# A change to a kernel

A Trainium2 kernel in Tile. Each change is traced through the code before it is run; then its result is given, and at the end why.

## The inputs

From the reference program:

~~~python
D_MODEL = 1024
BATCH = 1
SEQ = 512
DEPTH = 2
PLE_DIM = 256
R_HEADS = 4
R_DK = 64
R_DV = 128
R_CHUNK = 128
ROPE_BASE = 10000.0
M_HEADS = 4
M_DK = 64
M_DV = 128
M_CHUNK = 64
M_CONV = 4
AB_MIX = R_HEADS * R_DV + M_HEADS * M_DV
AB_SIZES = (R_HEADS * R_DK, R_HEADS * R_DK, R_HEADS * R_DV, R_HEADS * R_DV,
            M_HEADS * M_DK, M_HEADS * M_DK, M_HEADS * M_DV, M_HEADS * M_DV,
            M_HEADS, M_HEADS)
AB_COLS = sum(AB_SIZES)
N_HEADS = 16
N_KV_GROUPS = 2
HEAD_DIM = 64
CMP_BLOCK = 32
CMP_STRIDE = 16
CMP_HIDDEN = 256
SLC_BLOCK = 64
N_SELECT = 16
WINDOW = 512
Q_BLOCK = 128
NSA_SIZES = (N_HEADS * HEAD_DIM,) + (N_KV_GROUPS * HEAD_DIM,) * 6 + (N_HEADS * 3,)
NSA_COLS = sum(NSA_SIZES)
D_FF = 2816
FFN_CONV = 3
NEG = -1e30
BIG = 1e30
EPS = 1e-6
kernel_name = 'hybrid_retnet_mlstm_nsa_convffn'
~~~

The reference program's inputs, by name, type and shape:

~~~text
x: float32 [1, 512, 1024]
p: float32 [2, 1, 512, 256]
ab_norm_g: float32 [1, 1024]
ab_w_in: float32 [1, 1024, 3080]
ab_conv_w: float32 [1, 4, 512]
ab_conv_b: float32 [1, 512]
ab_ret_norm_g: float32 [1, 512]
ab_ig_b: float32 [1, 4]
ab_fg_b: float32 [1, 4]
ab_m_norm_g: float32 [1, 512]
ab_w_out: float32 [1, 1024, 1024]
nsa_norm_g: float32 [1, 1024]
nsa_w_in: float32 [1, 1024, 1840]
nsa_q_norm_g: float32 [1, 64]
nsa_k_norm_g: float32 [1, 3, 64]
nsa_cmp_pos_k: float32 [1, 32, 64]
nsa_cmp_pos_v: float32 [1, 32, 64]
nsa_cmp_w1k: float32 [1, 2048, 256]
nsa_cmp_w2k: float32 [1, 256, 64]
nsa_cmp_w1v: float32 [1, 2048, 256]
nsa_cmp_w2v: float32 [1, 256, 64]
nsa_gate_b: float32 [1, 48]
nsa_w_out: float32 [1, 1024, 1024]
ffn_norm_g: float32 [2, 1024]
ffn_w_up: float32 [2, 1024, 5632]
ffn_conv_w: float32 [2, 3, 2816]
ffn_conv_b: float32 [2, 2816]
ffn_w_down: float32 [2, 2816, 1024]
ple_w: float32 [2, 256, 1024]
ple_norm_g: float32 [2, 1024]
ple_gate_norm_g: float32 [2, 1024]
ple_w_gate: float32 [2, 1024, 1024]
~~~

## The kernel

This version passes the check below. Parts that the changes do not touch are left out, as marked.

~~~python
from collections import defaultdict
from contextlib import ExitStack, contextmanager
import numpy as np
import concourse.bass as bass
import concourse.tile as tile
from concourse import mybir
from concourse._compat import with_exitstack
from concourse.masks import make_identity
F32 = mybir.dt.float32
F32R = mybir.dt.float32r
BF16 = mybir.dt.bfloat16
I32 = mybir.dt.int32
AF = mybir.ActivationFunctionType
ALU = mybir.AluOpType
AX = mybir.AxisListType.X
PSUM = bass.MemoryType.PSUM
P = 128
T = 512
NTT = T // P
D = 1024
KD = D // P
FF = 2816
NF = FF // P
PARTS = ((0, 8), (8, 16), (16, 22))
EPS = 1e-6
NEG = -1e30
OFF = (0, 512, 1024, 896)
# ... lines 28 to 33 stand in the diff
BANKS = {"a": 4, "b": 3, "o": 1}
AHEAD = 500
C_AB, C_NSA, C_FFN, C_PLE, C_PLG = 0, 8, 16, 32, 48
C_FCW = 64
C_FCB = C_FCW + 2 * 3 * NF
C_ACW = C_FCB + 2 * NF
C_ACB = C_ACW + 4 * 4
C_IG = C_ACB + 4
C_FG = C_IG + 1
C_NGB = C_FG + 1
C_POS = C_NGB + 1
C_ABG = C_POS + 64
# ... lines 46 to 49 left out
class Trunk:
    def __init__(self, ctx, tc, ins, out):
        self.tc, self.nc, self.I, self.out = tc, tc.nc, ins, out
# ... lines 53 to 57 left out
        self.const = ctx.enter_context(tc.tile_pool(name="const", bufs=1))
        self.wp = ctx.enter_context(tc.tile_pool(name="wp", bufs=3))
        self.yp = ctx.enter_context(tc.tile_pool(name="yp", bufs=28))
        self.scp = ctx.enter_context(tc.tile_pool(name="scp", bufs=6))
        self.tiny = ctx.enter_context(tc.tile_pool(name="tiny", bufs=4))
        self.pp = ctx.enter_context(tc.tile_pool(name="pp", bufs=2, space=PSUM))
        self.ones = self.const.tile([P, P], F32, name="ones")
        nc.gpsimd.memset(self.ones, 1.0)
        self.cols0 = self.const.tile([P, KD], F32, name="cols0")
        self.cols = self.const.tile([P, NCOL], F32, name="cols")
        self.hp = ctx.enter_context(tc.tile_pool(name="hp", bufs=1))
        self.dram = ctx.enter_context(tc.tile_pool(name="dram", bufs=1, space=bass.MemoryType.DRAM))
        self.ep = ctx.enter_context(tc.tile_pool(name="ep", bufs=1))
        self.h = [None] * KD
        self.ident = self.const.tile([P, P], F32, name="ident")
        make_identity(nc, self.ident)
        nc.scalar.activation(self.small(1), self.ones[:, 0:1], AF.Copy)
    def behind(self, *engines):
        traced = self.nc.cur_bb.bb.instructions
        stack = ExitStack()
        for e in engines:
            stack.enter_context(self.tc.issue_after(next(i for i in reversed(traced) if i.engine == e.engine)))
        return stack
    @contextmanager
    def in_source_order(self, *engines):
        traced = self.nc.cur_bb.bb.instructions
        last = traced[-1]
        yield
        begin = next(k for k in reversed(range(len(traced))) if traced[k] is last) + 1
        kinds = [e.engine for e in engines]
        ahead = {}
        for i in traced[begin:]:
# ... lines 90 to 93 left out
    def pair(self, k, dtype):
        return self.hp.tile([P, 2, T], dtype, name=self.nm("hp"), tag=f"hp{k}")
    def fetch(self, src, pairs=range(KD // 2)):
        for k in pairs:
            t = self.pair(k, F32)
            for b in range(2):
                m = 2 * k + b
                self.nc.sync.dma_start(t[:, b], src[m * P : (m + 1) * P])
                self.h[m] = t[:, b]
    def slot(self, k, dtype=F32):
        return self.ep.tile([P, 2, T], dtype, name=self.nm("ep"), tag=f"ep{k}")
    def nm(self, s):
        self.uid += 1
        return f"{s}_{self.uid}"
    def col(self, c, p0=0, p1=P):
        return (self.cols0 if c < KD else self.cols)[p0:p1, c : c + 1]
    def ps(self, tag):
        return self.pp.tile([P, T], F32, name=self.nm("ps"), tag=tag, bufs=BANKS[tag])
# ... lines 112 to 114 left out
    def sc(self):
        return self.scp.tile([P, T], F32, name=self.nm("sc"), tag="sc")
    def y(self):
        return self.yp.tile([P, T], F32R, name=self.nm("y"), tag="y")
    def small(self, n, p=P):
        return self.tiny.tile([p, n], F32, name=self.nm("tiny"), tag=f"t{n}")
    def split(self, hi, lo, src, eng=None):
        self.nc.scalar.activation(hi, src, AF.Copy)
        (eng or self.nc.vector).tensor_tensor(lo, src, hi.bitcast(F32), ALU.subtract)
    def load_late(self, src):
        raw = self.wp.tile([P, 1024], F32, name=self.nm("wr"), tag="wr")
        hi = self.wp.tile([P, 1024], F32R, name=self.nm("wh"), tag="wh")
        lo = self.wp.tile([P, 1024], F32R, name=self.nm("wl"), tag="wl")
        with self.tc.high_priority(offset=AHEAD):
            self.nc.sync.dma_start(raw, src)
        return (hi, lo), lambda: self.nc.scalar.activation(hi, raw, AF.Copy), lambda: self.nc.gpsimd.tensor_tensor(lo, raw, hi.bitcast(F32), ALU.subtract)
    def load(self, src, n=1024, cuts=1):
        nc = self.nc
        eng = {"v": nc.vector, "g": nc.gpsimd}[self.lo_seq[0]]
        self.lo_seq = self.lo_seq[1:] + self.lo_seq[0]
        raw = self.wp.tile([P, 1024], F32, name=self.nm("wr"), tag="wr")
        hi = self.wp.tile([P, 1024], F32R, name=self.nm("wh"), tag="wh")
        lo = self.wp.tile([P, 1024], F32R, name=self.nm("wl"), tag="wl")
        with self.tc.high_priority(offset=AHEAD):
            for c in range(cuts):
                s = slice(n // cuts * c, n // cuts * (c + 1))
                nc.sync.dma_start(raw[:, s], src[:, s])
                self.split(hi[:, s], lo[:, s], raw[:, s], eng)
        return hi, lo
    def mm3(self, out, ah, al, bh, bl, first, last):
        mm = self.nc.tensor.matmul
        mm(out, ah, bh, start=first, stop=False)
        mm(out, ah, bl, start=False, stop=False)
        mm(out, al, bh, start=False, stop=last)
    def packed(self, src):
        raw = self.wp.tile([P, 1024], F32, name=self.nm("wr"), tag="wr")
        w = self.wp.tile([P, 1024], F32R, name=self.nm("wh"), tag="wh").rearrange("p (k c m) -> p k c m", k=KD, c=2)
# ... lines 152 to 185 left out
    def acc_square(self, n, k, src):
# ... lines 187 to 190 left out
        else:
            sq = self.sc()
            nc.scalar.activation(sq, src, AF.Square)
            eng = nc.vector if k == KD - 1 else nc.gpsimd
# ... lines 195 to 201 left out
        hi, lo = self.y(), self.y()
        nc.scalar.activation(hi, self.h[k], AF.Copy, scale=g)
# ... lines 204 to 216 left out
        ps = self.ps("o")
# ... lines 218 to 230 left out
    def ws(self, src, n, w=None, cols=slice(0, T)):
        hi, lo = w or self.load(src)
        ps = self.bank()[:, cols]
# ... lines 234 to 238 left out
        def __init__(self, trunk, src, n, ts=range(NTT)):
# ... lines 240 to 258 left out
    def out_products(self, w, m, oh, ol):
        hi, lo = w
        ps = self.bank()
        for k in range(4):
            s = slice((m % 2) * 512 + k * P, (m % 2) * 512 + (k + 1) * P)
            self.mm3(ps, hi[:, s], lo[:, s], oh[k], ol[k], k == 0, k == 3)
        return ps
    def out_add(self, m, ps):
        self.nc.vector.tensor_tensor(self.h[m], self.h[m], ps, ALU.add)
    def out_proj(self, src, half, oh, ol):
        for m in range(KD):
            self.out_piece(src, half, m, oh, ol)
    def ab_mixer(self):
        nc, I, tc = self.nc, self.I, self.tc
        with ExitStack() as ctx:
# ... lines 274 to 392 left out
            def square(num):
                sq = self.sc()
# ... lines 395 to 436 left out
            def key_columns(gi):
                pt = self.ps("b")
# ... lines 439 to 498 left out
            ss = [ret_probs(b) for b in banks]
# ... lines 500 to 507 left out
            sq = [ret_out(hd, ss[hd], gs[hd]) for hd in range(2)]
# ... lines 509 to 511 left out
            ss = [ret_probs(b) for b in banks]
# ... lines 513 to 518 left out
            sq = [ret_out(2 + x, ss[x], g) for x, g in enumerate((g2, g3))]
# ... lines 520 to 543 left out
            for c in range(2):
                banks = pair_scores(mqk, c, ("a", "a", "b"))
                ss = [lstm_probs(banks[x], es[2 * c + x]) for x in range(2)]
                sums = [key_sums(es[2 * c + x]) for x in range(2)]
# ... lines 548 to 567 left out
            pt = self.ps("b")
# ... lines 569 to 588 left out
    def nsa_mixer(self):
        nc, I, tc = self.nc, self.I, self.tc
        self.keep = self.dram.tile([D, T], F32, name="keep")
        for m in (0, 1, 4, 5):
            nc.sync.dma_start(self.keep[m * P : (m + 1) * P], self.h[m])
        with ExitStack() as ctx:
            np_ = ctx.enter_context(tc.tile_pool(name="nsa", bufs=1))
# ... lines 596 to 620 left out
            def pt_tile(shape):
                return np_.tile(shape, F32R, name=self.nm("pt"), tag="pt1", bufs=4)
# ... lines 623 to 637 left out
            def gate_columns(sg):
                pt = self.ps("b")
# ... lines 640 to 643 left out
            def kv_evac(ps4):
                ss = self.small(16)
                keys = []
                for t in range(NTT):
# ... lines 648 to 654 left out
                    nc.scalar.activation(v[:, :, :, 0:64], pz[:, :, 1], AF.Copy, scale=r)
                    nc.vector.scalar_tensor_tensor(v[:, :, :, 64:128], pz[:, :, 1], r, v[:, :, :, 0:64].bitcast(F32), ALU.mult, ALU.subtract)
                    sq = self.sc()[:, 0:256].rearrange("p (b g d) -> p b g d", b=2, g=2)
                    nc.gpsimd.tensor_tensor(sq, kk, kk, ALU.mult)
                    nc.vector.tensor_reduce(ss[:, 4 * t : 4 * t + 4].rearrange("p (b g) -> p b g", b=2), sq, AX, ALU.add)
                    keys.append(kk)
                nc.vector.tensor_scalar(ss, ss, 1.0 / 64, EPS, ALU.mult, ALU.add)
                r = self.rsqrt(ss, 16)
                for t in range(NTT):
# ... lines 664 to 670 left out
            def key_stack(t, kk):
                st = np_.tile([P, 2, 2, 3, 64], F32R, name=self.nm("st"), tag="p", bufs=2)
                nc.scalar.activation(st[:, :, :, 1], kk, AF.Copy)
                nc.vector.tensor_tensor(st[:, :, :, 2], kk, st[:, :, :, 1].bitcast(F32), ALU.subtract)
                nc.gpsimd.tensor_copy(st[:, :, :, 0], st[:, :, :, 2])
                for a in range(2):
                    pk = self.ps("b")
                    for g in range(2):
                        for b in range(2):
                            src = st[:, b, g, 1 - a : 3 - a].bitcast(F32).rearrange("p a d -> p (a d)")
                            nc.tensor.transpose(pk[:, (2 * g + b) * P : (2 * g + b + 1) * P], src, self.ident)
                    for g in range(2):
                        nc.scalar.activation(kst[a][g][:, :, t * P : (t + 1) * P], pk[:, g * 256 : g * 256 + 256].rearrange("p (b s) -> p b s", b=2), AF.Copy)
            def blocks(which, hT):
                xf = np_.tile([P, 16, 64], F32, name=self.nm("xf"), tag="p", bufs=2)
                xs = [pt_tile([P, 8, 2, 64]) for _ in range(2)]
# ... lines 687 to 689 left out
                for g in range(2):
                    gs = slice(64 * g, 64 * g + 64)
                    for j2 in range(2):
                        for hf in range(2):
                            c0 = C_POS + 32 * which + 16 * j2 + 8 * hf
                            pos = self.cols[gs, c0 : c0 + 8].unsqueeze(2).to_broadcast([64, 8, 31])
                            nc.vector.tensor_tensor(xf[64 * j2 : 64 * j2 + 64, 8 * hf : 8 * hf + 8, 32 * g : 32 * g + 31], view[gs, j2, :, hf : hf + 31], pos, ALU.add)
# ... lines 697 to 699 left out
            def hidden(which, xs):
                ph = self.ps("b")
                for c in range(4):
                    hi, lo = self.load(I["w1"][which, c])
# ... lines 704 to 712 left out
                hid = self.sc()
                nc.scalar.activation(hid[0:64, 0:256], ph[64:128, 0:256], AF.Copy)
                nc.vector.tensor_tensor(hid[0:64, 0:256], hid[0:64, 0:256], ph[0:64, 0:256], ALU.add)
                nc.scalar.activation(hid[0:64, 0:256], hid[0:64, 0:256], AF.Gelu_apprx_tanh)
                return hid
            def hidden_t(hid, times):
                pt = self.ps("b")
                for q in range(2):
                    nc.tensor.transpose(pt[:, 64 * q : 64 * q + 64], hid[0:64, P * q : P * q + P], self.ident[0:64, 0:64])
                hh, hl = [self.y()[:, 0 : P * times].rearrange("p (x r b) -> p x r b", x=4, b=32) for _ in range(2)]
                self.split(hh, hl, pt[:, 0:P].rearrange("p (x b) -> p x b", x=4).unsqueeze(2).to_broadcast([P, 4, times, 32]))
                return hh, hl
            def second(which, hh, hl):
                po = self.ps("o")
                for g in range(1 + which):
                    out = po[:, 64 * g : 64 * g + 64] if which else po[0:64, 0:64]
                    for q in range(2):
                        ws = slice(P * which + 64 * q, P * which + 64 * q + 64)
                        xs = slice(2 * q + g, 2 * q + g + 2 - which)
                        ah, al = [x[:, xs].rearrange("p x r b -> p (x r b)") for x in (hh, hl)]
                        self.mm3(out, ah, al, w2[:, 0, ws], w2[:, 1, ws], q == 0, q == 1)
                return po
            def cmp_keys(po):
                kr = self.sc()
                nc.scalar.activation(kr[0:64, 0:64], po[0:64, 0:64], AF.Copy)
                nc.vector.tensor_tensor(kr[0:64, 64:128], kr[0:64, 0:64], kr[0:64, 0:64], ALU.mult)
                ss = self.small(1)
                nc.vector.tensor_reduce(ss[0:64], kr[0:64, 64:128], AX, ALU.add)
                nc.vector.tensor_scalar(ss[0:64], ss[0:64], 1.0 / 64, EPS, ALU.mult, ALU.add)
                r = self.rsqrt(ss[0:64], 1, 64)
                nc.vector.scalar_tensor_tensor(kr[0:64, 64:128], kr[0:64, 0:64], r, gains[0:64, 1], ALU.mult, ALU.mult)
                st = np_.tile([64, 3, 64], F32R, name="stc")
                nc.scalar.activation(st[:, 1], kr[0:64, 64:128], AF.Copy)
                nc.vector.tensor_tensor(st[:, 2], kr[0:64, 64:128], st[:, 1].bitcast(F32), ALU.subtract)
                nc.vector.tensor_copy(st[:, 0], st[:, 2])
                return st
            def cmp_keys_t(st):
                pk = self.ps("b")
                for a in range(2):
                    src = st[:, 1 - a : 3 - a].bitcast(F32).rearrange("p a d -> p (a d)")
                    nc.tensor.transpose(pk[:, 64 * a : 64 * a + 64], src, self.ident[0:64, 0:64])
                nc.scalar.activation(kc.rearrange("p a n -> p (a n)"), pk[:, 0:P], AF.Copy)
            def cmp_values(po):
                tmp = self.sc()
                for g in range(2):
                    hi, lo = tmp[:, P * g : P * g + 64], tmp[:, P * g + 64 : P * g + P]
                    nc.scalar.activation(hi.bitcast(F32R), po[:, 64 * g : 64 * g + 64], AF.Copy)
                    nc.vector.tensor_tensor(lo, po[:, 64 * g : 64 * g + 64], hi, ALU.subtract)
                    both = tmp[:, P * g : P * g + P].unsqueeze(1).to_broadcast([P, 4, P])
                    nc.vector.tensor_tensor(vc[g], both, rows4.unsqueeze(2).to_broadcast([P, 4, P]), ALU.mult)
            def q_copy(ps, t0):
                both = self.slot(2 + t0 // 2)
                for i in range(2):
# ... lines 766 to 776 stand in the diff
                scale = lambda: nc.vector.tensor_scalar(r, r, 0.125, None, ALU.mult)
# ... lines 778 to 786 stand in the diff
                    for c, st in enumerate(halves):
                        nc.vector.tensor_tensor(st[:, :, 1], z[:, 4 * c : 4 * c + 4], st[:, :, 0].bitcast(F32), ALU.subtract)
                return [lambda: eng.tensor_tensor(z, z, r[:, 8 * t : 8 * t + 8].unsqueeze(2).to_broadcast([P, 8, 64]), ALU.mult), high, low]
            def q_stack_t(sts, hd, tag):
                pk = self.ps(tag)
                for t in range(NTT):
                    nc.tensor.transpose(pk[:, t * P : (t + 1) * P], sts[t][hd % 8 // 4][:, hd % 4].bitcast(F32).rearrange("p a d -> p (a d)"), self.ident)
# ... lines 794 to 800 stand in the diff
                    me.c, me.tag, me.ps, me.e, me.mx, me.sm = c, tag, {}, self.sc(), self.small(16), self.small(16)
                    me.e3 = me.e.rearrange("p (r n) -> p r n", n=32)
                def products(me, jp):
                    ps = me.ps[jp] = self.ps(me.tag).rearrange("p (j h a n) -> p j h a n", j=2, h=4, a=2)
                    g = slice(32 * (me.c // 2), 32 * (me.c // 2) + 32)
                    for jj in range(2):
                        j = 2 * jp + jj
                        for q in range(4):
                            nc.tensor.matmul(ps[:, jj, q], qs[4 * me.c + q][:, j * P : (j + 1) * P], kc[:, :, g], start=True, stop=True)
                def masked(me, jp):
                    js, ps = slice(2 * jp, 2 * jp + 2), me.ps[jp]
                    e4 = me.e.rearrange("p (j h n) -> p j h n", j=4, h=4)[:, js]
                    nc.vector.tensor_tensor(e4, ps[:, :, :, 0], maskc[:, js].unsqueeze(2).to_broadcast([P, 2, 4, 32]), ALU.add)
                    nc.vector.tensor_tensor(e4, e4, ps[:, :, :, 1], ALU.add)
                def maxima(me):
                    nc.vector.tensor_reduce(me.mx, me.e3, AX, ALU.max)
                def shift(me):
                    nc.gpsimd.tensor_tensor(me.e3, me.e3, me.mx.unsqueeze(2).to_broadcast([P, 16, 32]), ALU.subtract)
                def exp(me):
                    nc.scalar.activation(me.e, me.e, AF.Exp)
                def factors(me):
                    nc.vector.tensor_reduce(me.sm, me.e3, AX, ALU.add)
                    nc.vector.reciprocal(me.sm, me.sm)
                    sm3 = me.sm.rearrange("p (j h) -> p j h", j=4)
                    nc.vector.tensor_tensor(sm3, sm3, gate[:, :, 4 * me.c : 4 * me.c + 4, 0], ALU.mult)
                def scaled(me):
                    nc.gpsimd.tensor_tensor(me.e3, me.e3, me.sm.unsqueeze(2).to_broadcast([P, 16, 32]), ALU.mult)
                def turned(me):
                    me.pt = self.ps(me.tag)
                    for j in range(NTT):
                        nc.tensor.transpose(me.pt[:, j * P : (j + 1) * P], me.e[:, j * P : (j + 1) * P], self.ident)
                def high(me):
                    pcs[me.c] = [self.y(), self.y()]
                    nc.scalar.activation(pcs[me.c][0], me.pt, AF.Copy)
                def low(me):
                    nc.vector.tensor_tensor(pcs[me.c][1], me.pt, pcs[me.c][0].bitcast(F32), ALU.subtract)
            parts, unscaled = {}, []
            def scores(hd, j, bs):
                g, nb = hd // 8, len(bs)
                w = (j + 1) * P
                qt, br = qs[hd][:, j * P : w], slice(bs[0], bs[-1] + 1)
                nmx = np_.tile([P, nb], F32, name=self.nm("nmx"), tag=f"sm{nb}", bufs=4)
                if bs[0] == 0:
                    parts[j] = [np_.tile([P, 2], F32, name=self.nm("sm"), tag="sums", bufs=4), []]
                sm, prs = parts[j]
                pr = np_.tile([P, T], F32, name=self.nm("pr"), tag="pr", bufs=6)[:, 0 : nb * w].rearrange("p (b s) -> p b s", b=nb)
# ... lines 847 to 850 left out
                nc.vector.tensor_reduce(nmx, s, AX, ALU.max, negate=True)
                for b in range(nb):
                    nc.scalar.activation(pr[:, b], s[:, b], AF.Exp, bias=nmx[:, b : b + 1], accum_out=sm[:, bs[b] : bs[b] + 1])
                    prs.append(pr[:, b])
                if bs[-1] == 1:
                    unscaled.append((sm, prs, hd, j))
                return pr
            def scale(ended):
                for sm, prs, hd, j in ended:
                    nc.vector.reciprocal(sm, sm)
                    for b in range(2):
# ... lines 862 to 882 stand in the diff
                if hd not in pos:
                    pos[hd] = self.ps("o")
                    ch, cl = pcs[hd // 4]
                    nc.tensor.matmul(pos[hd], vc[g][:, q % 4], ch, start=True, stop=False)
                    nc.tensor.matmul(pos[hd][0:64], vc[g][:, q % 4, 0:64], cl, start=False, stop=False)
                po = pos[hd]
                for b in bs:
                    for i in reversed(range(2 * c + 2)):
                        if i == 2 * c + 1:
                            at, cols = slice(7, 8) if c else slice(2, 3), slice(256 * c + P, 256 * c + 256)
# ... lines 893 to 899 stand in the diff
            def out_copy(hd):
                if hd == 15:
                    part[2] = self.sc()
                    nc.scalar.activation(part[2][0:64], pos[hd][64:128], AF.Copy)
                    return
                whole = self.sc()
                nc.scalar.activation(whole, pos[hd], AF.Copy)
                if hd % 2 == 0:
                    part[0], part[1] = whole, self.sc()
                    nc.sync.dma_start(part[1][0:64], whole[64:128])
                else:
                    nc.sync.dma_start(part[0][64:128], whole[0:64])
                    nc.sync.dma_start(part[1][64:128], whole[64:128])
            def out_parts(hd):
                one, two = part[0], part[1]
                hi, lo = self.y(), self.y()
                outs[hd // 8][0].append(hi)
                outs[hd // 8][1].append(lo)
                if hd == 15:
                    return [
                        lambda: nc.vector.tensor_tensor(one[64:128], pos[hd][0:64], part[2][0:64], ALU.add),
                        lambda: nc.vector.tensor_tensor(one[0:64], one[0:64], two[0:64], ALU.add),
                        lambda: self.split(hi, lo, one),
                    ]
                return [
                    lambda: nc.gpsimd.tensor_tensor(one, one, two, ALU.add),
                    lambda: nc.gpsimd.tensor_copy(hi, one),
                    lambda: nc.gpsimd.tensor_tensor(lo, one, hi.bitcast(F32), ALU.subtract),
                ]
            self.lo_seq = "v"
            w2r = self.sc()
            nc.sync.dma_start(w2r[:, 0:256], I["w2"])
            w2 = np_.tile([P, 2, 256], F32R, name="w2")
            self.split(w2[:, 0], w2[:, 1], w2r[:, 0:256])
            hT, sg = thin()
            kv = self.Tokens(self, I["w_kv"], n)
# ... lines 936 to 941 left out
            q0 = self.Tokens(self, I["w_q"][0], n)
# ... lines 943 to 950 left out
            po = second(0, *hkt)
            st = cmp_keys(po)
            sts = []
            zq = [q_copy(q0.ps[0:2], 0), q_copy(q0.ps[2:4], 2)]
            ss = self.small(32)
            r, root = q_factor(ss)
            steps = [f for t in range(NTT) for f in q_sums(zq, ss, t, nc.vector)] + root
            for f in steps + [f for t in range(NTT) for f in q_norm(zq, r, t, sts, nc.vector)]:
                f()
            hv = hidden(1, xv)
            q1 = self.Tokens(self, I["w_q"][1], n)
            q1.steps(0, 2)
            hvt = hidden_t(hv, 4)
            cmp_keys_t(st)
            q1.steps(2, 3)
            qs, pcs = [], {}
            for hd in range(4):
                q_stack_copy(hd, q_stack_t(sts, hd, "b"))
            q1.steps(3, 4)
            cmp_values(second(1, *hvt))
            part, pts, pos, outs = [None] * 3, {}, {}, [([], []), ([], [])]
            comp = Compressed(0, "b")
            for f in (lambda: comp.products(0), lambda: comp.products(1), lambda: comp.masked(0), lambda: comp.masked(1), comp.maxima, comp.shift):
                f()
            sts1 = []
# ... lines 976 to 1052 stand in the diff
                        out_copy(hd)
                    if 0 <= step - LAG < len(seq):
                        hd, j, bs = seq[step - LAG]
                        lows = probs(hd, j, bs, live.pop(step - LAG))
                        if j % 2 == 0:
                            ready[step + VALUES_LAG].append((hd, j // 2, bs))
                    ended = unscaled[:]
                    unscaled.clear()
                    if step < len(seq):
                        live[step] = scores(*seq[step])
                    scale(ended)
# ... lines 1064 to 1076 stand in the diff
            self.lo_seq = "v"
            self.out_proj(I["w_nso"], 1, *outs[1])
        return emb
    def ffn(self, i, e):
        nc, I, tc = self.nc, self.I, self.tc
        with ExitStack() as ctx:
            fp = ctx.enter_context(tc.tile_pool(name=f"ffn{i}", bufs=1))
            n = self.norm_in(C_FFN + 8 * i)
            gt = {}
            def mm_up(f):
                self.cycle = ("a", "b")
                return self.ws(I["w_up"][i, f], n), self.ws(I["w_up"][i, NF + f], n)
            def act_up(f, pa, pb):
                a = fp.tile([P, T], F32, name=self.nm("a"), tag="a", bufs=3)
                nc.vector.tensor_tensor(a, pa, n.b, ALU.mult)
                c = self.sc()
                cw = C_FCW + 3 * NF * i + 3 * f
                nc.scalar.activation(c, a, AF.Identity, scale=self.col(cw + 2), bias=self.col(C_FCB + NF * i + f))
                nc.vector.scalar_tensor_tensor(c[:, 1:], a[:, 0 : T - 1], self.col(cw + 1), c[:, 1:], ALU.mult, ALU.add)
                nc.vector.scalar_tensor_tensor(c[:, 2:], a[:, 0 : T - 2], self.col(cw), c[:, 2:], ALU.mult, ALU.add)
# ... lines 1097 to 1099 left out
                hi = fp.tile([P, T], F32R, name=self.nm("gh"), tag="g", bufs=22)
                lo = fp.tile([P, T], F32R, name=self.nm("gl"), tag="g", bufs=22)
                self.split(hi, lo, c)
                gt[f] = (hi, lo)
            def down(part):
                f0, f1 = PARTS[part]
                for m in range(KD):
                    hi, lo = self.load(I["w_down"][i, m, :, f0 * P : f1 * P], (f1 - f0) * P)
                    ps = self.bank()
                    for f in range(f0, f1):
                        s = slice((f - f0) * P, (f - f0 + 1) * P)
                        self.mm3(ps, hi[:, s], lo[:, s], gt[f][0], gt[f][1], f == f0, f == f1 - 1)
                    nc.vector.tensor_tensor(self.h[m], self.h[m], ps, ALU.add)
            first = mm_up(0)
            e.back()
            self.norm_scale(n)
            act_up(0, *first)
            part = 0
            for f in range(1, NF):
                act_up(f, *mm_up(f))
                e.later(f - 1)
                if f == PARTS[part][1]:
                    down(part)
                    part += 1
            down(part)
            self.cycle = ("a",)
    class Embed:
        def __init__(self, trunk, i, place, away=None):
            self.k, self.i, self.place, self.away = trunk, i, place, away
            self.n, self.e = Norm(), []
        def step(self, m):
            if m == 0:
# ... lines 1132 to 1145 stand in the diff
            self.k.nc.scalar.activation(e, ps, AF.Copy)
            if self.away is not None:
                self.k.nc.sync.dma_start(self.away[m * P : (m + 1) * P], e)
            self.e.append(e)
        def back(self):
            tr = self.k
            if self.away is not None:
                self.e = [tr.y().bitcast(F32) for _ in range(KD)]
                for m in range(KD):
                    tr.nc.sync.dma_start(self.e[m], self.away[m * P : (m + 1) * P])
        def later(self, i):
            tr = self.k
            if i < KD:
                tr.acc_square(self.n, i, self.e[i])
            elif i == KD:
                tr.norm_scale(self.n)
            elif i <= 2 * KD:
                e = self.e[i - KD - 1]
                tr.nc.gpsimd.tensor_tensor(e, e, self.n.b, ALU.mult)
    def ple_gate(self, i, e, last):
        nc, I = self.nc, self.I
        n = self.norm_in(C_PLG + 8 * i)
        for m in range(KD):
            w = self.load(I["w_plg"][i, m])
            cuts = 2 if last and m == KD - 1 else 1
            for c in range(cuts):
# ... lines 1172 to 1175 left out
                t = self.sc()[:, cs]
# ... lines 1177 to 1179 left out
                nc.vector.tensor_tensor(self.h[m][:, cs], self.h[m][:, cs], t, ALU.add)
                if last:
# ... lines 1182 to 1191 left out
def _blocks(w):
    k, n = w.shape
# ... lines 1194 to 1196 left out
def _thin(w):
    return w.reshape(KD, P, -1).transpose(1, 0, 2).reshape(P, -1)
def _halves(w):
    return w.reshape(2, 4, P, 4, 2, P).transpose(0, 3, 2, 4, 1, 5).reshape(2, 4, P, 1024)
def _rotary():
# ... lines 1202 to 1208 left out
    for idx in range(4):
        for s in range(2):
            dec = np.exp(lg[(idx % 2) * 2 + s] * t) if idx < 2 else 0.125 * np.exp(-lg[(idx % 2) * 2 + s] * t)
# ... lines 1212 to 1215 left out
def _layout(v):
# ... lines 1217 to 1222 left out
    a["cols0"] = cols[:, 0:KD].copy()
# ... lines 1224 to 1234 left out
    for w, name in enumerate(("nsa_cmp_pos_k", "nsa_cmp_pos_v")):
# ... lines 1236 to 1256 left out
    a["w_q"] = np.stack([_rows(w[:, 0:512]), _rows(w[:, 512:1024])])
# ... lines 1258 to 1281 left out
~~~

## The check

Each version is built for the chip and then run in the instruction-level simulator with its race detector on. The run must end, and the outputs must be finite and agree with the reference within bounds. A version can fail by a data race, a semaphore race, a deadlock, NaN or inf, wrong values, a read of memory that it has not written, or a refusal by the build. The simulator fills memory that was never written with NaN and refuses most reads of bytes that still belong to an earlier tile. Tile gives a tile its slot at its first write; tiles of one tag take their slots in the order in which the code first writes them, while other ready work may be reordered; a deadlock over slots is found when the kernel is built.

## Change 1, to the kernel above

~~~diff
--- before.py
+++ after.py
@@ -28,6 +28,7 @@
 SPAN = 1280
 WARM = 10
 LAG, VALUES_LAG, OUT_WAIT = 4, 2, 3
+PACE, SLACK = 1800, 1000
 EMBED_AT = (0, 1, 2, 6, 12, 17, 22, 27)
 OUT_AT = (60, 65, 70, 75, 80, 85, 99, 103)
 UNITS = ((3, (0,)), (3, (1,)), (2, (0,)), (2, (1,)), (1, (0, 1)), (0, (0, 1)))
@@ -766,11 +767,11 @@
                     nc.scalar.activation(both[:, i], ps[i], AF.Copy, scale=n.r[:, t0 + i : t0 + i + 1])
                 return both
             def q_sums(zq, ss, t, eng):
-                z, sq = zq[t // 2][:, t % 2], self.sc()
-                return [
-                    lambda: eng.tensor_tensor(sq, z, z, ALU.mult),
-                    lambda: nc.vector.tensor_reduce(ss[:, 8 * t : 8 * t + 8], sq.rearrange("p (h d) -> p h d", h=8), AX, ALU.add),
-                ]
+                z, sq = zq[t // 2][:, t % 2], []
+                def squares():
+                    sq.append(self.sc())
+                    eng.tensor_tensor(sq[0], z, z, ALU.mult)
+                return [squares, lambda: nc.vector.tensor_reduce(ss[:, 8 * t : 8 * t + 8], sq[0].rearrange("p (h d) -> p h d", h=8), AX, ALU.add)]
             def q_factor(ss):
                 r, root = self.rsqrt_parts(ss, 32)
                 mean = lambda: nc.vector.tensor_scalar(ss, ss, 1.0 / 64, EPS, ALU.mult, ALU.add)
@@ -778,9 +779,10 @@
                 return r, [mean] + root + [scale]
             def q_norm(zq, r, t, sts, eng):
                 z = zq[t // 2][:, t % 2].rearrange("p (h d) -> p h d", h=8)
-                halves = [self.y().rearrange("p (h a d) -> p h a d", h=4, a=2) for _ in range(2)]
+                halves = []
                 sts.append(halves)
                 def high():
+                    halves.extend(self.y().rearrange("p (h a d) -> p h a d", h=4, a=2) for _ in range(2))
                     for c, st in enumerate(halves):
                         nc.scalar.activation(st[:, :, 0], z[:, 4 * c : 4 * c + 4], AF.Copy)
                 def low():
@@ -794,7 +796,10 @@
                 return pk
             def q_stack_copy(hd, pk):
                 q = self.y()
-                nc.scalar.activation(q, pk, AF.Copy)
+                if hd % 2:
+                    nc.vector.tensor_copy(q, pk)
+                else:
+                    nc.scalar.activation(q, pk, AF.Copy)
                 qs.append(q)
             class Compressed:
                 def __init__(me, c, tag):
@@ -862,21 +867,21 @@
                         nc.gpsimd.tensor_scalar(prs[b], prs[b], sm[:, b : b + 1], gate[:, j, hd, 1 + b : 2 + b], ALU.mult, ALU.mult)
             def probs(hd, j, bs, pr):
                 c, w = j // 2, (j + 1) * P
-                for b in bs:
-                    if (hd, c, b) not in pts:
-                        pts[hd, c, b] = [np_.tile([P, 8 if c else 3, P], F32R, name=self.nm("pt"), tag=f"pt{c}", bufs=4) for _ in range(2)]
+                first = bs[0] if c else 0
+                if (hd, c, first) not in pts:
+                    shape = [P, 1, 8, P] if c else [P, 2, 3, P]
+                    tiles = [np_.tile(shape, F32R, name=self.nm("pt"), tag=f"pt{c}", bufs=4 if c else 2) for _ in range(2)]
+                    for b in bs:
+                        pts[hd, c, b] = tiles, 0 if c else b
                 pt = self.ps("b")
                 at = slice(j % 2, j % 2 + 2 * j + 1, 2) if c else slice(j, 2 * j + 1)
-                low = []
                 for n in range(len(bs)):
                     for i in range(j + 1):
                         nc.tensor.transpose(pt[:, n * w + i * P : n * w + (i + 1) * P], pr[:, n, i * P : (i + 1) * P], self.ident)
-                for n, b in enumerate(bs):
-                    hi, lo = [x[:, at] for x in pts[hd, c, b]]
-                    src = pt[:, n * w : (n + 1) * w].rearrange("p (i s) -> p i s", i=j + 1)
-                    nc.scalar.activation(hi, src, AF.Copy)
-                    low.append((lo, src, hi.bitcast(F32)))
-                return low
+                hi, lo = [x[:, :, at] for x in pts[hd, c, bs[0]][0]]
+                src = pt[:, 0 : len(bs) * w].rearrange("p (b i s) -> p b i s", b=len(bs), i=j + 1)
+                nc.scalar.activation(hi, src, AF.Copy)
+                return lo, src, hi.bitcast(F32)
             def values(hd, c, bs):
                 g, q = hd // 8, hd % 8
                 last = c == 0
@@ -893,7 +898,8 @@
                         else:
                             at, cols = slice(2 * i, 2 * i + 2), slice(256 * c, 256 * c + 256)
                         for part in (1, 0):
-                            src = pts[hd, c, b][part][:, at].rearrange("p a s -> p (a s)")
+                            tiles, n = pts[hd, c, b]
+                            src = tiles[part][:, n, at].rearrange("p a s -> p (a s)")
                             m = 64 if part else P
                             nc.tensor.matmul(po[0:m, cols], vv[i][:, b, g, 0:m], src, start=False, stop=last and b == 1 and i == 0 and part == 0)
                 return last
@@ -976,77 +982,98 @@
             zq = [q_copy(q1.ps[0:2], 0), q_copy(q1.ps[2:4], 2)]
             emb = self.Embed(self, 1, lambda m: self.y().bitcast(F32), self.dram.tile([D, T], F32, name="emb"))
             emb.inputs()
-            emb.w = self.load(I["w_ple"][1, 0])
-            todo = defaultdict(list)
-            def then(step, *fs):
-                for i, f in enumerate(fs):
-                    if f is not None:
-                        todo[step + i].append(f)
+            ew = [self.load(I["w_ple"][1, 0])]
+            seq = [(hd, *u) for hd in range(16) for u in UNITS]
+            todo, load = defaultdict(list), {e: defaultdict(int) for e in "TVSG"}
+            for step, (hd, j, bs) in enumerate(seq):
+                n, w = len(bs), len(bs) * (j + 1)
+                load["T"][step] += 110 * w + 60 * n
+                load["V"][step] += 150 + 135 * w
+                load["S"][step] += 350 * n + 107 * w
+                load["T"][step + LAG] += 110 * w
+                load["V"][step + LAG] += 150 + 135 * w
+                load["S"][step + LAG] += 150 + 107 * w
+                if bs[-1] == 1:
+                    load["V"][step + 1] += 150
+                    load["G"][step + 1] += 700 + 214 * (j + 1)
+                if j % 2 == 0:
+                    load["T"][step + LAG + VALUES_LAG] += 920 + 450 * (j == 2 and bs[0] == 0)
+                if j == 0:
+                    load["S"][step + LAG + VALUES_LAG + 1] += 600
+            def fits(e, step, n):
+                late = 0
+                for k in range(step + 12):
+                    late = max(0, late + load[e][k] + n * (k == step) - PACE)
+                    if k >= step and late > SLACK:
+                        return False
+                return True
+            def then(step, *jobs):
+                for e, n, f in jobs:
+                    while not fits(e, step, n):
+                        step += 1
+                    load[e][step] += n
+                    todo[step].append(f)
+                    step += 1
+                return step
             def stack(sts, hd, s0):
                 got = []
-                then(s0, lambda: got.append(q_stack_t(sts, hd, "a")), lambda: q_stack_copy(hd, got[0]))
+                copy = "VS"[hd % 2 == 0], 620, lambda: q_stack_copy(hd, got[0])
+                last = then(s0, ("T", 440, lambda: got.append(q_stack_t(sts, hd, "a"))), copy)
+                assert last <= 6 * hd, ("stack", hd, last)
             def comp_first(c, s0):
-                def begin():
-                    x = got["x"] = Compressed(c, "a")
-                    x.products(0)
-                def second():
-                    got["x"].products(1)
-                    got["x"].masked(0)
-                def third():
-                    got["x"].masked(1)
-                    got["x"].maxima()
                 got = {}
-                then(s0, begin, second, third, lambda: got["x"].shift(), None, lambda: got["x"].exp())
-                comp_last(got, s0 + 6)
-            def comp_last(got, s0):
+                x = lambda name, *a: lambda: getattr(got["x"], name)(*a)
+                last = then(s0, ("T", 530, lambda: (got.update(x=Compressed(c, "a")), got["x"].products(0))))
+                then(last, ("V", 840, x("masked", 0)))
+                last = then(last, ("T", 530, x("products", 1)), ("V", 840, x("masked", 1)))
+                comp_last(got, last, ("V", 680, x("maxima")), ("G", 1050, x("shift")))
+            def comp_last(got, s0, *jobs):
                 x = lambda name: lambda: getattr(got["x"], name)()
-                then(s0, x("factors"), x("scaled"), None, x("turned"), x("high"), x("low"))
+                last = then(s0, *jobs, ("S", 630, x("exp")), ("V", 1100, x("factors")), ("G", 1050, x("scaled")), ("T", 440, x("turned")), ("S", 600, x("high")), ("V", 690, x("low")))
+                return last
             def late(step, src, use):
                 got = []
-                then(max(step - 7, 0), lambda: got.extend(self.load_late(src)), None, lambda: got[1](), lambda: got[2]())
-                then(step, lambda: use(got[0]))
+                todo[max(step - 8, 0)].append(lambda: got.extend(self.load_late(src)))
+                then(max(step - 6, 2), ("S", 1060, lambda: got[1]()), ("G", 1500, lambda: got[2]()))
+                todo[step].append(lambda: use(got[0]))
             def embed(m, s0):
                 got = []
-                then(s0, lambda: got.append(emb.products(m)), lambda: emb.keep(m, got[0]))
+                then(s0, ("T", 1360, lambda: got.append(emb.products(m, ew[m // 4]))), ("S", 600, lambda: emb.keep(m, got[0])))
             def out_first(m, s0):
                 got = []
-                then(s0, lambda: got.append(self.out_products(wo[m // 2], m, *outs[0])), None, lambda: self.out_add(m, got[0]))
+                then(s0, ("T", 2720, lambda: got.append(self.out_products(wo[m // 2], m, *outs[0]))), ("V", 690, lambda: self.out_add(m, got[0])))
             wo = {}
-            then(0, comp.exp)
             comp_last({"x": comp}, 1)
             for i in range(4):
                 stack(sts, 4 + i, 2 + 2 * i)
             comp_first(1, 11)
             ss1 = self.small(32)
             r1, root1 = q_factor(ss1)
+            last = 0
             for t in range(NTT):
-                def sums(t=t):
-                    a, b = q_sums(zq, ss1, t, nc.gpsimd)
-                    a()
-                    then(10 + 2 * t + 2, b)
-                def norm(t=t):
-                    a, b, c = q_norm(zq, r1, t, sts1, nc.gpsimd)
-                    a()
-                    then(24 + 2 * t + 2, b, c)
-                then(10 + 2 * t, sums)
-                then(24 + 2 * t, norm)
-            then(19, lambda: [f() for f in root1[:2]], root1[2], root1[3], lambda: [f() for f in root1[4:]])
+                a, b = q_sums(zq, ss1, t, nc.gpsimd)
+                last = max(last, then(9 + 2 * t, ("G", 1050, a), ("V", 690, b)))
+            for k in (0, 4, 7):
+                last = then(last, ("V", 600, lambda k=k: [f() for f in root1[k : k + (4 if k == 0 else 3)]]))
+            for t in range(NTT):
+                a, b, c = q_norm(zq, r1, t, sts1, nc.gpsimd)
+                ready_at = then(last + 2 * t, ("G", 1050, a), ("S", 800, b), ("V", 800, c))
             for i in range(4):
-                stack(sts1, 8 + i, 34 + 2 * i)
+                stack(sts1, 8 + i, ready_at + 2 * i)
+            comp_first(2, ready_at + 9)
+            for i in range(4):
                 stack(sts1, 12 + i, 52 + 2 * i)
-            comp_first(2, 42)
             comp_first(3, 61)
-            late(EMBED_AT[4], I["w_ple"][1, 1], lambda w: setattr(emb, "w", w))
+            late(EMBED_AT[4], I["w_ple"][1, 1], lambda w: ew.append(w))
             for i in range(4):
                 late(OUT_AT[2 * i], I["w_nso"][0, i], lambda w, i=i: wo.update({i: w}))
             for m in range(KD):
                 embed(m, EMBED_AT[m])
                 out_first(m, OUT_AT[m])
-            then(51, lambda: self.fetch(self.keep, (0, 2)))
-            seq = [(hd, *u) for hd in range(16) for u in UNITS]
+            todo[51].append(lambda: self.fetch(self.keep, (0, 2)))
             live, ready, done = {}, defaultdict(list), []
             with self.in_source_order(nc.tensor, nc.vector, nc.scalar, nc.gpsimd):
-                for step in range(len(seq) + LAG + VALUES_LAG + 8):
+                for step in range(len(seq) + 40):
                     lows, sums = [], done[:]
                     done.clear()
                     for hd in sums:
@@ -1064,13 +1091,13 @@
                     if sums == [15]:
                         for f in out_parts(15):
                             f()
-                    for lo, src, hi in lows:
-                        nc.vector.tensor_tensor(lo, src, hi, ALU.subtract)
+                    if lows:
+                        nc.vector.tensor_tensor(*lows, ALU.subtract)
                     for hd, c, bs in ready.pop(step, ()):
                         if values(hd, c, bs):
                             done.append(hd)
                             if hd % 2 and hd < 15:
-                                then(step + OUT_WAIT, lambda step=step, hd=hd: then(step + OUT_WAIT + 1, *out_parts(hd)))
+                                todo[step + OUT_WAIT].append(lambda step=step, hd=hd: then(step + OUT_WAIT + 1, *zip("GGG", (1290, 620, 1290), out_parts(hd))))
                     for f in todo.pop(step, ()):
                         f()
             assert not todo and not ready
@@ -1132,14 +1159,14 @@
                 self.inputs()
             if m % 4 == 0:
                 self.w = self.k.load(self.k.I["w_ple"][self.i, m // 4])
-            self.keep(m, self.products(m))
+            self.keep(m, self.products(m, self.w))
         def inputs(self):
             self.p = [x.rearrange("p (k t) -> p k t", k=2) for x in self.k.load(self.k.I["pT"][self.i])]
-        def products(self, m):
+        def products(self, m, w):
             ps = self.k.bank()
             for k in range(2):
                 s = slice(((m % 4) * 2 + k) * P, ((m % 4) * 2 + k + 1) * P)
-                self.k.mm3(ps, self.w[0][:, s], self.w[1][:, s], self.p[0][:, k], self.p[1][:, k], k == 0, k == 1)
+                self.k.mm3(ps, w[0][:, s], w[1][:, s], self.p[0][:, k], self.p[1][:, k], k == 0, k == 1)
             return ps
         def keep(self, m, ps):
             e = self.place(m)
~~~

### Trace

1. Hunks, in order.
 - `PACE, SLACK = 1800, 1000`: planner constants.
 - `q_sums`, `q_norm`: the `sc` and `y` tiles are now created when the job runs.
 - `q_stack_copy`: odd heads are copied by VectorE from PSUM.
 - `probs`: tiles become `[P, 1, 8, P]` (`pt1`, 4 bufs) and `[P, 2, 3, P]` (`pt0`, 2 bufs), with one hi copy and one lo subtract per unit.
 - `values`: reads `tiles, n`.
 - Planner: `load`, `fits` and `then` place each job at the first step that fits; `comp_first(2, ready_at + 9)` replaces step 42.
 - Loop: `*lows`, and 40 extra steps. Embed: `products(m, w)`.

2. Do the `probs` tiles agree with `values`? For c=0, `first` is 0; j=1 writes blocks 1:3 and j=0 writes block 0, for both b. `values` reads 2:3 and 0:2 under index b. For c=1, j=3 writes 1,3,5,7 and j=2 writes 0,2,4; the reads are 7, 4:6, 2:4 and 0:2. All are written. `pt0` holds 2 tiles of 6·128 words where it held 4 of 3·128, so its space is equal. The PSUM source is at most 2·256 = 512 columns. `tensor_tensor(*lows, ALU.subtract)` gets (lo, src, hi), with one PSUM input. Closed.

3. Are the deferred tiles bound before use? `squares` appends `sq[0]` before the reduce runs; `high` extends `halves` before `low`, and `sts.append(halves)` keeps order over t. The first eight heads run these lists in order. The odd-head copy reads PSUM on VectorE, which is legal, and writes a 4-byte dtype to SBUF. Closed.

4. The planner decides trace steps, so it is run by hand. The phase is p = step mod 6, from UNITS. Base V by phase: 1395, 1245, 1395, 975, 1530, 1260 (p4, for instance, is 690 score + 690 probs + 150 reciprocal). Base S: 1849, 1249, 1249, 1035, 1706, 1492. Base T: 830, 830, 2200, 1530, 1000, 1700. Base G: 914, 0, 1556, 0, 1342, 1128. The first steps are lighter.

5. `comp_last({"x": comp}, 1)`: exp 1, factors 2, scaled 3, turned 4, high 5, low 6. Head 0 first reads `pcs[0]` at unit index 2 + LAG 4 + VALUES_LAG 2 = step 8. Closed. Stack copies for heads 4 to 7 land at 3, 5, 7, 9, so `qs.append` keeps head order.

6. `comp_first(1, 11)`: products 11 and 12, masked 12 and 13, maxima 14 (backlog 435, 720, 995, within 1000), shift 15, exp 16, factors 17, scaled 18, turned 19, high 20, low 21. Its first reader is at step 32. Closed.

7. `q_sums` for the second half. Squares go to G at 9, 11, 13, 15. The reduces on V:
 - t=0 at 10.
 - t=1: 12 gives 1125, and 15 leads to 1150 at step 17; it goes to 18.
 - t=2 at 19 (backlog 980).
 - t=3: 19, 20, 21 give 1670, 1265, 1130; it goes to 22.
 So `last` = 23. Root groups land at 23, 25 (24 gives 1115) and 26, so `last` = 27.

8. `q_norm`:
 - t=0: G 27, S 28, V 29.
 - t=1: G 29, S 31 (30 gives 1247), V 32.
 - t=2: G 31, S 32 (backlog 945), V 33.
 - t=3: G 33, S 34 (886), V 35.
 `ready_at` = 36. Stacks 8 to 11 have transposes at 36, 38, 40, 42 and copies at 37, 39, 41, 43; the assert limits 48 to 66 hold and `qs` order holds.

9. Do the held `sc` tiles (6 bufs) run out? At step 18 the live ones are `part[0]`, `part[1]`, compressed `e` and three squares, that is six, and `out_copy(1)` asks for a seventh on ScalarE. VectorE's reduce of the t=1 square at 18 sits behind the subtract of step 18, which waits for ScalarE's hi copy behind `out_copy`. However, `e` is freed by `turned` at 19 on TensorE, whose GpSimd input at 18 needs `factors` of 17. That path avoids the blocked copy if enough "a" banks are free; lines 847 to 850 are left out, so the bank count cannot be settled. This stays possible, not certain.

10. `comp_first(2, 45)` is the remaining chain with a moved start.
 - T 530 at 45: 2060, backlog 260; `last` = 46.
 - `masked(0)` at 46: V 1530+840, backlog 570.
 - `products(1)` at 46: T 1530, fits. `masked(1)` at 47: 1260+840, backlog 870.
 - `maxima` at 48: 1395+680 gives 870+275 = 1145 > SLACK, rejected. At 49: backlog 465, then 1925 gives 590, accepted.
 - `shift` at 50: G 2606, backlog 806, accepted. `exp` at 51: S 1665.
 - `factors` at 52: V 2630, backlog 830. `scaled` at 53: G 2178, backlog 378.
 - `turned` at 54: T 1270. `high` at 55: S 1849. `low` at 56: V 2085, accepted.
 Even with no rejection `low` would be at 55; the one rejection moves it to 56.

11. When is `pcs[2]` first read? Head 8 starts at index 48, and its unit (2, (0,)) is index 50. Its `probs` run at 54 and `ready[step + VALUES_LAG]` queues `values(8, 1, (0,))` for 56. There `if hd not in pos` takes `ch, cl = pcs[hd // 4]` and issues `matmul(pos[hd][0:64], vc[g][:, q % 4, 0:64], cl, ...)`. Within a step, `for hd, c, bs in ready.pop(step, ())` comes before `for f in todo.pop(step, ())`. So at step 56 the matmul is written before `low`. `high` at 55 made both `y` tiles but wrote only `pcs[2][0]`.

12. Could anything else write `cl` earlier? Only `low` writes `pcs[me.c][1]`. Jobs planned later (stacks 12 to 15, late, embed, out) cannot move one already placed, and the only assert on placement is in `stack`. Dependency tracking cannot order a read behind a write that the code makes later. The previous version had `low` at 42+11 = 53, before 56. Followed to failure.

13. Remaining places: the `late` load for step 12 puts its hi copy at S 6 (backlog peak 870) and lo at G 7, before its use at 12. `ew` gets its second entry in `todo[12]`, before any embed job that reads it. Closed.

14. Ranking: the read of `pcs[2][1]` before its first write follows from the planner's own numbers on every schedule. The `sc` stall of step 9 is only possible. The forecast is a read of a tile not yet written, by head 8's first compressed-value matmuls.

Verdict before the run: it reads memory that it has not written, or goes out of bounds (chance of passing: 8 in 100).

### Result

The version deadlocked.

~~~text
DeadlockException: Deadlock detected!
Tile wr_1764_8985 (needed by I-8988, InstDMACopy from kernel.py::142) is waiting for a slot of tag 'wr' of pool 'wp' (bufs=3); all of that tag's slots are held by wr_1703_8621, wr_1754_8917, wr_1759_8951.
Tile wh_1704_8622 (needed by I-8680, InstActivation from kernel.py::131) is waiting for a slot of tag 'wh' of pool 'wp' (bufs=3); all of that tag's slots are held by wh_1435_7603, wh_1517_7909, wh_1586_8172.
Tile ps_1737_8749 (needed by I-8750, InstMatmult from kernel.py::880) is waiting for a slot of tag 'b' of pool 'pp' (bufs=3); all of that tag's slots are held by ps_1722_8684, ps_1729_8707, ps_1736_8740.
If the tiles on a line above must be live at the same time, raise bufs= for their tag or give some of them another tag.
  line 1305, in kernel: with tile.TileContext(nc) as tc:
~~~

## Trying a fix

Line 131 is `load_late`'s hi copy; line 880 is the transpose in `probs`. `out_first` asks for T 2720, but `fits` allows 1800 + 1000, so base T may be at most 80. It is at least 830, so every product slides to step 100 or later, while `late` still follows `OUT_AT`. The fourth `wh` copy (wh_1704) then waits for three earlier weights. ScalarE stops, tag `b` stays full, and TensorE cannot reach the products that free `wh`. Products and adds need their fixed steps back; more buffers would only hide the slide. Head 7's third GpSimd part lands at 60, so the first product moves to 61. Separately, `low` of `comp_first(2)` at 56 follows its reader; starting at `ready_at + 8` puts it at 55.

~~~diff
--- before.py
+++ after.py
@@ -31,5 +31,5 @@
 PACE, SLACK = 1800, 1000
 EMBED_AT = (0, 1, 2, 6, 12, 17, 22, 27)
-OUT_AT = (60, 65, 70, 75, 80, 85, 99, 103)
+OUT_AT = (61, 65, 70, 75, 80, 85, 99, 103)
 UNITS = ((3, (0,)), (3, (1,)), (2, (0,)), (2, (1,)), (1, (0, 1)), (0, (0, 1)))
 BANKS = {"a": 4, "b": 3, "o": 1}
@@ -1042,5 +1042,8 @@
             def out_first(m, s0):
                 got = []
-                then(s0, ("T", 2720, lambda: got.append(self.out_products(wo[m // 2], m, *outs[0]))), ("V", 690, lambda: self.out_add(m, got[0])))
+                load["T"][s0] += 2720
+                load["V"][s0 + 2] += 690
+                todo[s0].append(lambda: got.append(self.out_products(wo[m // 2], m, *outs[0])))
+                todo[s0 + 2].append(lambda: self.out_add(m, got[0]))
             wo = {}
             comp_last({"x": comp}, 1)
@@ -1061,5 +1064,5 @@
             for i in range(4):
                 stack(sts1, 8 + i, ready_at + 2 * i)
-            comp_first(2, ready_at + 9)
+            comp_first(2, ready_at + 8)
             for i in range(4):
                 stack(sts1, 12 + i, 52 + 2 * i)
~~~

The first weight is last read at 65, long before the fourth hi copy at 93, so `wh` has a free slot. Weight copies land at 56/57, 68/69, 74/75 and 93/95, before their uses. The copy for head 11 at 43 precedes products at 44, and `low` at 55 precedes the read at 56. Remaining risks are PSUM slots around steps 61 to 63, where compressed products and an output product overlap, and deadlines in left-out lines. Chance of passing: 77 in 100.

The patched version passed the check.

The run confirms that the patched version builds and passes; it was not run on a chip. The patch cures the slot fault but takes the output products and their adds out of the planner's pacing. "It is at least 830" is not true of every step: steps 6 to 95 keep to it, but steps 96 and 97 carry 330, and step 100 carries 0. "Products and adds need their fixed steps back" is too strong: fetches that followed the placed products, or smaller jobs, were not tried. Neither `OUT_AT` 61 nor `ready_at + 8` was tested alone. `late`, `comp_last` and `out_parts` still lack an assert that they finish before their readers.

## Why change 1 failed

The rule: a slot frees only when its tile's readers are done, and an engine kept in source order cannot pass a waiting instruction. It comes from Tile's slots and `in_source_order`.

Before the change, fixed steps in `then` put the first weight's two products at 60 and 65, well before the fourth weight's copy.

The second fault has its own rule: a read is ordered only behind writes that the code makes before it. Within one step `ready` is emptied before `todo`, so `low` must run by step 55 for the values of step 56. The fixed start at 42 gave 53.

On the printed loads the fix had to keep a third order: head 7's last part at 60 would be written after a product at 60, whose `todo` entry is older. In change 1 itself the product slid to step 100, so this order was not broken there.

On a chip. The build stops while the instructions are being ordered, so no program exists and nothing reaches a chip.

The trace in hindsight. No step placed `out_first`. Step 4 wrote the T base as "830, 830, 2200, 1530, 1000, 1700", and step 12 named "out" only to say, rightly, that it "cannot move one already placed"; it never asked where those jobs land themselves. Step 13 followed only the `late` load for step 12 and skipped the four `w_nso` weights against `wp`'s 3 bufs.

Step 10's "2060, backlog 260" is false: step 44 carries 2200 and hands on 400, so the TensorE backlog at 45 is 660, still within 1000. The placements of steps 10 and 11 recount correctly: `low` lands at 56, after that step's `values`. It is a second fault by the code, but no run showed it, since the build stopped first; the patched version moves `low` to 55. Calling it the first failure was wrong: a slot deadlock is found at build, before any simulated read. Step 9's `sc` stall is not in the message.

To carry over. When a planner starts placing jobs by a load limit, put its largest job into the limit with the lightest base load, then check whether tiles fetched at fixed steps still free their slots before the next fetch needs one.
